# A change to a kernel

A Trainium2 kernel in raw Bass. Each change is traced through the code before it is run; then its result is given, and at the end why.

## The inputs

From the reference program:

~~~python
D_MODEL = 1024
BATCH = 1
SEQ = 2048
DEPTH = 2
BLOCK = 128
MLA_HEADS = 6
MLA_Q_RANK = 192
MLA_KV_RANK = 128
MLA_NOPE = 64
MLA_ROPE = 32
MLA_V = 64
DIFF_HEADS = 4
DIFF_QK = 32
DIFF_V = 64
SWA_HEADS = 6
SWA_KV_HEADS = 2
SWA_DIM = 64
WINDOW = 128
W_MLA = MLA_HEADS * MLA_V
W_DIFF = DIFF_HEADS * DIFF_V
W_SWA = SWA_HEADS * SWA_DIM
D_MIX = W_MLA + W_DIFF + W_SWA
IN_SIZES = (MLA_Q_RANK, MLA_KV_RANK, MLA_ROPE,
            DIFF_HEADS * 2 * DIFF_QK, DIFF_HEADS * 2 * DIFF_QK, W_DIFF,
            W_SWA, SWA_KV_HEADS * SWA_DIM, SWA_KV_HEADS * SWA_DIM,
            D_MIX)
D_IN = sum(IN_SIZES)
REL_BUCKETS = 32
REL_MAX_DIST = 128
BIAS_HEADS = DIFF_HEADS + SWA_HEADS
ROPE_THETA = 10000.0
DEEPNORM_ALPHA = (2 * DEPTH) ** 0.25
DEEPNORM_BETA = (8 * DEPTH) ** -0.25
kernel_name = "hymba_style_mla_diff_swa_encoder"
_drawn_inputs = setup_inputs
def setup_inputs(seed: int = 0) -> dict:
    key = jax.random.key(seed)
    ks = jax.random.split(key, 14)
    f32 = jnp.float32
    nrm = lambda k, shape, sc: jax.random.normal(k, shape, f32) * sc
    return {
        "x": nrm(ks[0], (BATCH, SEQ, D_MODEL), 1.0),
        "w_in": nrm(ks[1], (DEPTH, D_MODEL, D_IN), D_MODEL ** -0.5),
        "mla_q_norm": 1.0 + nrm(ks[2], (DEPTH, MLA_Q_RANK), 0.02),
        "mla_kv_norm": 1.0 + nrm(ks[3], (DEPTH, MLA_KV_RANK), 0.02),
        "mla_w_uq": nrm(ks[4], (DEPTH, MLA_Q_RANK, MLA_HEADS * (MLA_NOPE + MLA_ROPE)), MLA_Q_RANK ** -0.5),
        "mla_w_ukv": nrm(ks[5], (DEPTH, MLA_KV_RANK, MLA_HEADS * (MLA_NOPE + MLA_V)), MLA_KV_RANK ** -0.5),
        "diff_lambda": nrm(ks[6], (DEPTH, 4, DIFF_QK), 0.1),
        "diff_subln": 1.0 + nrm(ks[7], (DEPTH, DIFF_V), 0.02),
        "swa_sink": nrm(ks[8], (DEPTH, SWA_HEADS), 0.5),
        "rel_bias": nrm(ks[9], (REL_BUCKETS, BIAS_HEADS), 0.3),
        "w_out": nrm(ks[10], (DEPTH, D_MIX, D_MODEL), DEEPNORM_BETA * D_MIX ** -0.5),
        "ln_g": 1.0 + nrm(ks[11], (DEPTH, D_MODEL), 0.02),
        "ln_b": nrm(ks[12], (DEPTH, D_MODEL), 0.02),
    }
def setup_inputs(seed=0):
    import zlib
    import numpy as np
    out = dict(_drawn_inputs(seed))
    spreads = {}
    factors = {'mla_q_norm': 8.0,
     'mla_kv_norm': 8.0,
     'mla_w_uq': 3.834,
     'mla_w_ukv': 3.647,
     'diff_lambda': 8.0,
     'diff_subln': 8.0,
     'swa_sink': 64.0,
     'rel_bias': 4.791}
    for name, (base, spread) in spreads.items():
        noise = np.random.default_rng([zlib.crc32(name.encode()), seed]).standard_normal(out[name].shape)
        drawn = base * np.exp(spread * noise) if base else spread * noise
        out[name] = __import__('jax').numpy.asarray(drawn.astype(out[name].dtype))
    for name, factor in factors.items():
        out[name] = (out[name] * factor).astype(out[name].dtype)
    return out
~~~

## The kernel

This version passes the check below. Parts that the changes do not touch are left out, as marked.

~~~python
import math
from contextlib import ExitStack
import numpy as np
import concourse.bass as bass
from concourse import mybir
ALU = mybir.AluOpType
ACT = mybir.ActivationFunctionType
F32 = mybir.dt.float32
F32R = mybir.dt.float32r
AX = mybir.AxisListType
ds = bass.ds
DEPTH = 2
SEQ = 2048
D = 1024
P = 128
KD = D // P
NB = SEQ // P
CH = 512
NCH = SEQ // CH
MLA_HEADS, Q_RANK, KV_RANK, NOPE, ROPE, DV = 6, 192, 128, 64, 32, 64
DIFF_HEADS, DIFF_QK = 4, 32
SWA_HEADS, SWA_KV, SWA_DIM, WINDOW = 6, 2, 64, 128
GRP = SWA_HEADS // SWA_KV
D_MIX = (MLA_HEADS + DIFF_HEADS + SWA_HEADS) * DV
REL_BUCKETS, REL_MAX_DIST = 32, 128
# ... lines 26 to 32 left out
N_RAW, N_SPLIT = 8, 8
N_TILES = N_RAW + N_SPLIT
V_HEADS = MLA_HEADS + DIFF_HEADS + SWA_KV
REL_W = 4 * P - 1
# ... lines 37 to 41 left out
O_ROWS, SUMS = 4, 4
def lam_init(layer):
    return 0.8 - 0.6 * math.exp(-0.3 * layer)
def build(nc, x, w_in, w_lat, w_val, q_norm, kv_norm, w_uq, w_uk, w_uv, lam_vecs, subln, sink, rel_bias,
          w_out, ln_g, ln_b, c_ident, c_rope, c_rope_tok, c_onehot, c_window, c_sides, c_blocks, c_rows,
          c_scales, c_pairs, out):
    dram = lambda name, shape: nc.dram_tensor(name, shape, F32).ap()
    rel_d = dram("rel_d", (BIAS_HEADS, REL_W))
    skew_d = dram("skew_d", (BIAS_HEADS, P * REL_W))
    band_d = dram("band_d", (DIFF_HEADS, 2, P, 3 * P))
    band_f_d = dram("band_f_d", (SWA_HEADS, P, 3 * P))
    side_d = dram("side_d", (DIFF_HEADS, 32, SEQ))
    block_d = dram("block_d", (32, SEQ))
    raw_d = dram("raw_d", (N_RAW, P, SEQ))
    split_d = dram("split_d", (2, N_SPLIT * P, SEQ))
    mq_d = dram("mq_d", (MLA_HEADS, 2, NOPE + ROPE, SEQ))
    mk_d = dram("mk_d", (MLA_HEADS, 2, NOPE, SEQ))
    kr_d = dram("kr_d", (2, ROPE, SEQ))
    v_d = dram("v_d", (V_HEADS, P, NB, DV))
    o_d = dram("o_d", (D_MIX, SEQ))
    x1_d = dram("x1_d", (SEQ, D))
    with ExitStack() as top:
        ident = top.enter_context(nc.sbuf_tensor("ident", [P, P], F32))
        ident_r = top.enter_context(nc.sbuf_tensor("ident_r", [P, P], F32R))
        ones = top.enter_context(nc.sbuf_tensor("ones", [P, P], F32))
        psum = top.enter_context(nc.psum_tensor("psum", [P, 8, 512], F32))
        totals = top.enter_context(nc.sbuf_tensor("totals", [P, 2, NB, DIFF_HEADS], F32))
        shared = (nc, top, ident, ident_r, ones, psum)
        y_late = nc.alloc_semaphore("y_late")
        tiles = carried_tiles(nc, top)
        over, handed = top.enter_context(ExitStack()), None
        for layer in range(DEPTH):
            src = x if layer == 0 else x1_d
            dst = out if layer == DEPTH - 1 else x1_d
            tables = (rel_bias, c_onehot, c_window, c_sides, c_blocks, c_rows, c_scales,
                      rel_d, skew_d, band_f_d) if layer == 0 else None
            with ExitStack() as ahead:
                carry = tiles, carried_semaphores(nc, layer, ahead)
                input_projection(shared, layer, carry, handed, y_late, c_ident, src, w_in, w_lat, w_val, q_norm, kv_norm, w_uq, w_uk,
                                 w_uv, c_rope, c_rope_tok, raw_d, split_d, mq_d, mk_d, kr_d, v_d)
# ... lines 82 to 90 stand in the diff
def stage(shared, name):
    nc = shared[0]
    ctx = ExitStack()
    used = []
    def sem(n):
        used.append(nc.alloc_semaphore(f"{name}_{n}"))
        return used[-1]
# ... lines 98 to 101 left out
    sb = lambda n, shape, dt=F32: ctx.enter_context(nc.sbuf_tensor(f"{name}_{n}", shape, dt))
    two = lambda n: [sem(f"{n}{b}") for b in range(2)]
    return ctx, sb, sem, two
def carried_tiles(nc, top):
    sb = lambda n, shape, dt=F32: top.enter_context(nc.sbuf_tensor(f"carry_{n}", shape, dt))
    GROUP = 3 * P
    weights = sb("weights", [P, 4 * KD * GROUP], F32R)
    firsts = sb("firsts", [P, 4 * SEQ], F32R)
    rows = sb("rows", [P, NB * DV + 2 * CH])
    pair = rows[:, NB * DV:NB * DV + 2 * CH].rearrange("p (a n) -> p a n", a=2)
    ups = sb("ups", [P, 2 * MLA_HEADS * (NOPE + 2 * ROPE)], F32R)
    part = lambda t, n, size: t[:, n * size:(n + 1) * size]
    tokens = [part(weights, n, KD * GROUP).rearrange("p (k n) -> p k n", n=GROUP) for n in range(4)]
    latent = [part(weights, n, SEQ) for n in range(6)]
    maps = lambda t, n: part(t, n, 2 * SEQ).rearrange("p (m n) -> p m n", n=SEQ)
    return {
# ... lines 118 to 121 left out
        "band_odd": weights[:, 4 * SEQ:4 * SEQ + 6 * P].rearrange("p (a n) -> p a n", a=2),
        "x_lo": firsts[:, :].rearrange("p (k n) -> p k n", n=SEQ // 2),
        "q_op": maps(firsts, 0), "k_op": maps(firsts, 1),
        "x_rows": rows[:, 0:NB * DV], "v_op": rows[:, 0:NB * DV].rearrange("p (b d) -> p b d", d=DV),
# ... lines 126 to 128 left out
        "keys": part(firsts, 0, 2 * SEQ).rearrange("p (h n) -> p h n", n=SEQ),
        "keys_lo": part(firsts, 1, 2 * SEQ).rearrange("p (h n) -> p h n", n=SEQ),
        "w_hi": weights[:, 0:KD * D].rearrange("p (k n) -> p k n", n=D),
        "z_hi": weights[:, KD * D:KD * D + 4 * KD * P].rearrange("p (b k n) -> p b k n", b=2, n=2 * P),
        "w_lo": firsts[:, :].rearrange("p (k n) -> p k n", n=D),
        "uq_hi": ups[:, :].rearrange("p (b n) -> p b n", b=2),
        "band": ups[:, 0:6 * P].rearrange("p (a n) -> p a n", a=2),
        "m_rows": ups[0:SEQ // 2 // P, 6 * P:8 * P].rearrange("p (b n) -> p b n", b=2),
        "vecs": sb("vecs", [P, 4, DIFF_QK]),
        "sinks": sb("sinks", [P, SWA_HEADS]),
        "first_band": rows[:, NB * DV:NB * DV + 4 * 2 * P].rearrange("p (h n) -> p h n", h=4),
        "row_max": sb("row_max", [P, 2, SEQ // 2 // P, NCH]),
        "neg_max": sb("neg_max", [P, 2, SEQ // 2 // P]),
    }
# ... lines 143 to 148 stand in the diff
        nc.clear_and_free_semaphores(list(sems.values()))
        nc.all_engine_barrier()
    ahead.callback(clear)
    return sems
def load_latent_leads(sp, h, q_a, k_a, loaded, mq_d, mk_d, kr_d):
    inc = lambda dst, src: sp.dma_start(dst.bitcast(F32), src).then_inc(loaded, 16)
# ... lines 155 to 170 left out
def input_projection(shared, layer, carry, handed, y_late, c_ident, x, w_in, w_lat, w_val, q_norm, kv_norm, w_uq, w_uk, w_uv, c_rope, c_rope_tok,
                     raw_d, split_d, mq_d, mk_d, kr_d, v_d):
    nc, top, ident, ident_r, ones, psum = shared
    ctx, sb, sem, two = stage(shared, f"in{layer}")
# ... lines 175 to 181 left out
    WSLOTS, SLOTS = 2, 3
# ... lines 183 to 223 left out
    carry, carry_sems = carry
    x_lo, x_rows, wl_hi, wl_lo, wv_hi, wv_lo, rot_a, rot_b, uq_hi = (
        carry[n] for n in ("x_lo", "x_rows", "wl_hi", "wl_lo", "wv_hi", "wv_lo", "rot_a", "rot_b", "uq_hi"))
    q_a, k_a, q_b, k_b, q_rest, k_rest, row_max, neg_max, m_rows = (
        carry[n] for n in ("q_a", "k_a", "q_b", "k_b", "q_rest", "k_rest", "row_max", "neg_max", "m_rows"))
    a_loaded, s_loaded, m_loaded, rest_loaded, ones_in_place, swept, maxed, negated, m_turned, m_copied = (
        carry_sems[n] for n in ("a_loaded", "s_loaded", "m_loaded", "rest_loaded", "ones_set", "swept", "maxed",
                                "negated", "m_turned", "m_copied"))
    with ctx:
# ... lines 233 to 257 left out
        GROUPS = [(wl_hi, wl_lo, w_lat, 0, 0), (wl_hi, wl_lo, w_lat, 1, 1), (wv_hi, wv_lo, w_val, 0, 2),
# ... lines 259 to 311 left out
        with nc.Block() as block:
            @block.sync
            def _(sp):
# ... lines 315 to 363 left out
                def store_tile(g):
# ... lines 365 to 373 left out
                    sp.dma_start(split_d[0, rows, at], out[:, s, :]).then_inc(out_stored[s], 16)
                    sp.wait_ge(tile_lo, split_count(g))
                    s = slot_of["low", g]
                    sp.dma_start(split_d[1, rows, at], out[:, s, :]).then_inc(out_stored[s], 16)
# ... lines 378 to 619 left out
            def _(act):
# ... lines 621 to 675 left out
                for hf in range(2):
# ... lines 677 to 711 left out
                    for t in range(N_TILES):
# ... lines 713 to 717 left out
                        if hf == 1 and t == SWEPT_AT:
# ... lines 719 to 721 left out
                            for a in range(2):
                                row = a * NOPE + ROPE
# ... lines 724 to 861 left out
def load_diff_head(sp, h, q_op, k_op, v_op, band, loaded, v_loaded, split_d, v_d, band_d, side_d, block_d):
    inc = lambda dst, src: sp.dma_start(dst.bitcast(F32), src).then_inc(loaded, 16)
    for m in range(2):
        row = h * (2 * DIFF_QK) + m * DIFF_QK
# ... lines 866 to 875 left out
def latent_attention(shared, layer, tables, carry, lam_vecs, split_d, band_d, side_d, block_d,
                     mq_d, mk_d, kr_d, v_d, o_d):
    nc, top, ident, ident_r, ones, psum = shared
    ctx, sb, sem, two = stage(shared, f"mla{layer}")
    K, H = NOPE + ROPE, MLA_HEADS
    HALF = SEQ // 2
    UNITS, STEPS = 2 * H, 2 * H * NB
    QB = HALF // P
    LEAD, LAG, RING = 4, 2, 6
    S0, A0, PV, AUX = 0, 4, 6, 7
# ... lines 886 to 888 left out
    carry, carry_sems = carry
    o_out, q_rest, k_rest, row_max, neg_max, m_rows = (
        carry[n] for n in ("o_out", "q_rest", "k_rest", "row_max", "neg_max", "m_rows"))
    o_stored = [carry_sems[f"o_stored{b}"] for b in range(2)]
    swept, maxed, negated, m_turned, m_copied = (
        carry_sems[n] for n in ("swept", "maxed", "negated", "m_turned", "m_copied"))
    with ctx:
        q_a, k_a, q_b, k_b = ([carry[n], sb(n, [P, SEQ], F32R)] for n in ("q_a", "k_a", "q_b", "k_b"))
        v_op = sb("v_op", [P, 2, NB, DV])
# ... lines 898 to 902 left out
        scored, exped, pool_added, pv_done, pv_copied, z_psum, o_ready = (
# ... lines 904 to 934 left out
        with nc.Block() as block:
            @block.sync
            def _(sp):
# ... lines 938 to 961 left out
                if tables:
# ... lines 963 to 969 left out
                    for h in range(BIAS_HEADS):
                        row = skew_d[h, P - 1:P - 1 + P * (REL_W - 1)].rearrange("(p n) -> p n", p=P)
                        sp.dma_start(tiles[:, h, :], row[:, 0:3 * P]).then_inc(toeplitz, 16)
                for u in range(UNITS):
# ... lines 974 to 987 left out
                    if u == LAST - 3:
# ... lines 989 to 994 left out
                        sp.dma_start(carry["vecs"][:, :, :], lam_vecs[layer:layer + 1].rearrange("o a n -> o (a n)")
                                     .partition_broadcast(P)).then_inc(carry_sems["lam_loaded"], 16)
            @block.tensor
            def _(pe):
# ... lines 999 to 1008 left out
                def turn_max(u):
                    pe.wait_ge(negated, u + 1)
                    if u >= 2:
                        pe.wait_ge(o_ready, PIECES * (u - 1))
# ... lines 1013 to 1029 left out
                def rest(s):
                    u, kb = s // NB, s % NB
                    h, c = u // 2, u % 2
                    if kb == 0:
                        pe.wait_ge(m_loaded[u % 2], 32 * (u // 2 + 1))
                        if s == 0:
                            pe.wait_ge(carry_sems["ones_set"], 2)
                            pe.wait_ge(carry_sems["rest_loaded"], 32)
# ... lines 1038 to 1042 left out
                def product(s):
# ... lines 1044 to 1054 left out
                    last.then_inc(pv_done, 1)
                def total(u):
# ... lines 1057 to 1059 left out
                    if u >= 1:
                        pe.wait_ge(o_ready, PIECES * u)
# ... lines 1062 to 1090 left out
            def _(act):
                def shift(u):
                    act.wait_ge(m_turned, u + 1)
                    nc.scalar.activation(m_rows[:, u % 2, :], psum[0:QB, AUX, 0:P], ACT.Copy).then_inc(m_copied, 1)
                    act.wait_ge(m_copied, u + 1)
                    h, c = u // 2, u % 2
                    for a in range(2):
                        row = a * NOPE + ROPE
# ... lines 1099 to 1101 left out
                def raw_out(u):
                    act.wait_ge(pv_done, NB * (u + 1))
                    if u >= 2:
                        act.wait_ge(o_ready, PIECES * (u - 1))
                    nc.scalar.activation(o_raw[:, u % 2, :], psum[:, PV, :], ACT.Copy).then_inc(pv_copied, 1)
                for s in range(STEPS + LAG + 1):
# ... lines 1108 to 1110 left out
                    if s < STEPS:
                        act.wait_ge(scored, s + 1)
                        if s >= RING:
                            old = s - RING
                            act.wait_ge(pv_done, old + 1)
# ... lines 1116 to 1127 left out
                    if tables and NB <= s < NB + 4 * DIFF_HEADS + 4 and s % 2 == 0:
# ... lines 1129 to 1134 left out
                        nc.scalar.activation(side[:, n % 2, :].rearrange("p (b n) -> p b n", n=P),
                                             src[:, n % 2 * QB:(n % 2 + 1) * QB].unsqueeze(2).broadcast_to([32, QB, P]),
                                             ACT.Copy).then_inc(side_ready, 1)
# ... lines 1138 to 1140 left out
            def _(pool):
                done = 0
                for u in range(UNITS):
# ... lines 1144 to 1147 left out
                    for n, kb in enumerate(range(1, NB)):
# ... lines 1149 to 1153 left out
                        nc.gpsimd.tensor_tensor(acc, start, probs[:, s % RING, mine], ALU.add).then_inc(pool_added, 1)
# ... lines 1155 to 1166 left out
            def _(dve):
# ... lines 1168 to 1178 left out
                def divide(u, piece):
                    at = slice(piece * CH // PIECES, (piece + 1) * CH // PIECES)
                    if piece == 0:
                        dve.wait_ge(z_psum, u + 1)
                        dve.wait_ge(pv_copied, u + 1)
                        if u >= 2:
                            dve.wait_ge(o_stored[u % 2], 32 * (u // 2))
                    nc.vector.reciprocal(psum[:, AUX, at], psum[:, AUX, at]).then_inc(inverted, 1)
                    dve.wait_ge(inverted, PIECES * u + piece + 1)
                    nc.vector.tensor_tensor(o_out[:, u % 2, at], o_raw[:, u % 2, at], psum[:, AUX, at], ALU.mult
                                            ).then_inc(o_ready, 1)
                def divide_last():
                    dve.wait_ge(z_psum, UNITS)
                    dve.wait_ge(pv_copied, UNITS)
                    dve.wait_ge(o_stored[LAST % 2], 32 * (LAST // 2))
                    nc.vector.reciprocal(psum[:, AUX, :], psum[:, AUX, :]).then_inc(inverted, 1)
                    dve.wait_ge(inverted, PIECES * LAST + 1)
                    nc.vector.tensor_tensor(o_out[:, LAST % 2, :], o_raw[:, LAST % 2, :], psum[:, AUX, :], ALU.mult
                                            ).then_inc(o_ready, PIECES)
                def add_last(kb):
# ... lines 1199 to 1207 left out
                    nc.vector.tensor_tensor(acc, start, probs[:, s % RING, CH:HALF], ALU.add).then_inc(dve_added, 1)
                for s in range(STEPS + DRAIN + 2):
# ... lines 1210 to 1223 left out
                    if tables and s == T_AT + 1:
                        dve.wait_ge(t_loaded, 16 * 9)
                        for h in range(DIFF_HEADS):
# ... lines 1227 to 1229 left out
                            nc.vector.scalar_tensor_tensor(far_acc[:, h, :], sides[:, 1, :], far[0:32, 1, h:h + 1],
                                                           far_acc[:, h, :], ALU.mult, ALU.add).then_inc(chain, 1)
                        dve.wait_ge(chain, 2 * DIFF_HEADS)
                        nc.vector.tensor_copy(far_hi[:, :, :], far_acc[:, :, :]).then_inc(chain, 1)
                        dve.wait_ge(chain, 2 * DIFF_HEADS + 1)
                        nc.vector.tensor_scalar(far_acc[:, :, :], far_acc[:, :, :], rows[:, 0:1], None, ALU.mult
                                                ).then_inc(chain, 1)
                        dve.wait_ge(chain, 2 * DIFF_HEADS + 2)
                        nc.vector.scalar_tensor_tensor(side_b[:, :, :], far_hi[:, :, :], rows[:, 1:2], far_acc[:, :, :],
                                                       ALU.mult, ALU.add).then_inc(by_block, 1)
                    if tables and s == 2 * NB:
                        dve.wait_ge(toeplitz, 16 * BIAS_HEADS)
                        for h in range(DIFF_HEADS):
                            for n, side_of in enumerate((slice(0, P), slice(2 * P, 3 * P))):
                                nc.vector.tensor_scalar(tiles[:, h, side_of], tiles[:, h, side_of], far[:, n, h:h + 1],
                                                        None, ALU.subtract).then_inc(centred, 1)
                        dve.wait_ge(centred, 2 * DIFF_HEADS)
# ... lines 1247 to 1253 stand in the diff
    UNITS, GROUPS = H * NB, H * NB // 2
    HALF = SEQ // 2
    SLOTS, TURN, PV = 3, 6, 7
    FILL = 2 * (SLOTS + 1)
    DEEP, DEEP1 = 4, 3
# ... lines 1259 to 1276 stand in the diff
        row_max = sb("row_max", [P, 2, 2])
        part_shift = sb("part_shift", [P, 2, 2])
        shift = sb("shift", [P, 2, 2])
        part = sb("part", [P, DEEP1])
        late = sb("late", [P, UNITS - LATE])
        row_sum = sb("row_sum", [P, 2, 2, 2])
        inv1 = sb("inv1", [P, 2])
# ... lines 1284 to 1295 stand in the diff
        def turn_bank(n, c):
            return 0 if n >= LATE and c % 2 else TURN
        def slot_of(i):
            return i % (SLOTS + 1) if i < FILL else (i - FILL) % SLOTS
        def banks(n, m, half):
            slot = slot_of(4 * n + 2 * m + half)
            return psum[:, 2 * slot:2 * slot + 2, :]
        with nc.Block() as block:
            @block.sync
            def _(sp):
                def load(h):
                    b = h % 2
                    load_diff_head(sp, h, q_op[b], k_op[b], v_op[b], band[b], loaded[b], v_loaded[b], split_d, v_d,
                                   band_d, side_d, block_d)
# ... lines 1310 to 1316 stand in the diff
                    if h + 2 < H:
                        load(h + 2)
                    if h == H - 2:
                        for b in range(2):
                            sp.wait_ge(carry_sems[f"o_stored{b}"], 16 * 2 * MLA_HEADS)
                        sp.dma_start(carry["first_band"][:, :, :], band_f_d[0:4, :, P:3 * P].rearrange("h p n -> p h n")
                                     ).then_inc(carry_sems["first_band"], 16)
                        sp.dma_start(carry["sinks"][:, :], sink[layer:layer + 1, :].partition_broadcast(P)
                                     ).then_inc(carry_sems["first_sinks"], 16)
                        for part in range(2):
                            rows = slice((T_SK - T_DQ) * P, (T_SK - T_DQ) * P + SWA_KV * SWA_DIM)
                            src = split_d[part, rows, :].rearrange("(g d) n -> d g n", d=SWA_DIM)
                            if part == 0:
                                for r in range(2):
                                    sp.dma_start(carry["keys"][r * SWA_DIM:(r + 1) * SWA_DIM].bitcast(F32), src
                                                 ).then_inc(carry_sems["keys_loaded"], 16)
                            else:
                                sp.dma_start(carry["keys_lo"][0:SWA_DIM].bitcast(F32), src
                                             ).then_inc(carry_sems["keys_loaded"], 16)
                            rows = slice((T_SQ - T_DQ) * P, (T_SQ - T_DQ) * P + SWA_HEADS * SWA_DIM)
                            sp.dma_start(carry["queries"][part * SWA_DIM:(part + 1) * SWA_DIM, NCH - 1].bitcast(F32),
                                         split_d[part, rows, 0:CH].rearrange("(h d) n -> d h n", d=SWA_DIM)
                                         ).then_inc(carry_sems["q_loaded"], 16)
                for b in range(2):
                    sp.wait_ge(carry_sems[f"o_stored{b}"], 16 * 2 * MLA_HEADS)
# ... lines 1342 to 1346 left out
            def _(pe):
# ... lines 1348 to 1370 left out
                def turns(n, c):
                    if not 0 <= n < UNITS:
                        return
                    if n < LATE:
                        pe.wait_ge(mixed, 2 * n + c // 2 + 1)
                    elif c < 2:
                        pe.wait_ge(dve_mixed, n - LATE + 1)
                    else:
                        pe.wait_ge(mixed, 2 * LATE + n - LATE + 1)
# ... lines 1380 to 1392 left out
                    last.then_inc(turn_done, 1)
                def products(n, place):
# ... lines 1395 to 1398 left out
                    if chunk == 0 and g >= 1:
                        pe.wait_ge(o_ready, g)
# ... lines 1401 to 1405 left out
                    if chunk == 3:
                        last.then_inc(pv_done, 1)
# ... lines 1408 to 1427 left out
            def _(act):
                def exp(n, m, half):
                    if m == 0:
                        act.wait_ge(shifted, 2 * n + 1)
                        bias = shift[:, n % 2, 0:1]
                        if n >= DEEP:
                            act.wait_ge(turn_done, 4 * (n - DEEP + 1))
                    else:
# ... lines 1436 to 1441 left out
                        if n >= DEEP1:
                            act.wait_ge(mixed, 2 * (n - DEEP1 + 1))
# ... lines 1444 to 1446 left out
                    nc.scalar.activation(dst[:, half * HALF:(half + 1) * HALF].rearrange("p (a n) -> p a n", n=CH),
                                         banks(n, m, half), ACT.Exp, bias=bias,
                                         accum_out=row_sum[:, n % 2, m, half:half + 1]).then_inc(exped, 1)
                def parts(n):
                    act.wait_ge(shifted, 2 * n + 2)
                    nc.scalar.activation(part[:, n % DEEP1:n % DEEP1 + 1], part_shift[:, n % 2, 0:1], ACT.Exp,
                                         bias=shift[:, n % 2, 1:2], scale=-1.0).then_inc(parted, 1)
                def scale(n):
                    act.wait_ge(ratio_ready, n + 1)
                    first = probs1[:, n % DEEP1, HALF:HALF + CH]
                    nc.scalar.activation(first, first, ACT.Copy, scale=ratio[:, n % 2:n % 2 + 1]).then_inc(act_scaled, 1)
                def copy(n, c):
                    if not 0 <= n < UNITS:
                        return
                    act.wait_ge(turn_done, 4 * n + c + 1)
                    if n >= 4:
# ... lines 1463 to 1484 stand in the diff
                    copy(n - LAG, 1)
                    if on:
                        exp(n, 1, 1)
                    copy(n - LAG, 2)
                    if on:
                        parts(n)
                    if 1 <= n <= UNITS:
# ... lines 1492 to 1497 stand in the diff
                    for k, half in enumerate((0, 1) if n < LATE else (1,)):
                        at = slice(half * HALF, (half + 1) * HALF)
                        second = probs1[:, n % DEEP1, at]
                        factor = part[:, n % DEEP1:n % DEEP1 + 1] if half == 0 else 1.0
                        mine = second if half == 0 else probs1[:, n % DEEP1, HALF + CH:SEQ]
# ... lines 1503 to 1508 stand in the diff
                                                ).then_inc(mixed, 1)
                pool.wait_ge(o_ready, (H - 1) * (NB // 2))
                pool.wait_ge(mixed, LATE + UNITS)
                nc.gpsimd.memset(carry["keys_lo"][SWA_DIM:P].bitcast(F32), 0.0).then_inc(carry_sems["zeroed"], 1)
            @block.vector
            def _(dve):
                def maximum(n, m, half):
                    dve.wait_ge(scored, 4 * n + 2 * m + half + 1)
                    if m == 0:
                        nc.vector.tensor_reduce(row_max[:, n % 2, half:half + 1], banks(n, m, half), AX.XY, ALU.max
# ... lines 1519 to 1522 left out
                    nc.vector.tensor_reduce(part_shift[:, n % 2, half:half + 1], banks(n, m, half), AX.XY, ALU.max,
# ... lines 1524 to 1536 left out
                def ratios(n):
# ... lines 1538 to 1541 left out
                    nc.vector.tensor_scalar(totals[:, 0, qb, h:h + 1], row_sum[:, n % 2, 0, 0:1], row_sum[:, n % 2, 0, 1:2],
                                            None, ALU.add).then_inc(summed, 1)
# ... lines 1544 to 1549 left out
                    nc.vector.reciprocal(inv1[:, n % 2:n % 2 + 1], totals[:, 1, qb, h:h + 1]).then_inc(inverted, 1)
                    dve.wait_ge(inverted, n + 1)
                    if n >= 2:
                        dve.wait_ge(times_ratio, 2 * (n - 1))
                        dve.wait_ge(act_scaled, n - 1)
                    nc.vector.tensor_scalar(ratio[:, n % 2:n % 2 + 1], inv1[:, n % 2:n % 2 + 1],
                                            totals[:, 0, qb, h:h + 1], dots[:, 0:1], ALU.mult, ALU.mult
                                            ).then_inc(ratio_ready, 1)
                def copy(n, c):
                    if not 0 <= n < UNITS:
                        return
                    dve.wait_ge(turn_done, 4 * n + c + 1)
                    if n >= 4:
                        dve.wait_ge(pv_done, n // 2 - 1)
                    dst, src = copy_args(n, c)
                    nc.vector.tensor_copy(dst, src).then_inc(dve_copied, 1)
                def mix(n):
# ... lines 1567 to 1571 left out
                                            ).then_inc(late_ready, 1)
                    dve.wait_ge(late_ready, n - LATE + 1)
                    nc.vector.scalar_tensor_tensor(probs[:, n % DEEP, 0:HALF], probs1[:, n % DEEP1, 0:HALF],
                                                   factor, probs[:, n % DEEP, 0:HALF],
                                                   ALU.mult, ALU.add).then_inc(dve_mixed, 1)
                def output(g):
# ... lines 1578 to 1588 stand in the diff
                                            ).then_inc(lam_chain, 1)
                dve.wait_ge(lam_chain, 2)
                nc.vector.tensor_reduce(dots[:, 0:2], prod[:, :, :], AX.X, ALU.add).then_inc(dots_ready, 1)
                dve.wait_ge(dots_exp, 1)
                nc.vector.tensor_tensor(dots[:, 1:2], dots[:, 3:4], dots[:, 2:3], ALU.subtract).then_inc(lam_chain, 1)
                dve.wait_ge(lam_chain, 3)
                nc.vector.tensor_scalar(dots[:, 0:1], dots[:, 1:2], -lam_init(layer), None, ALU.add
# ... lines 1596 to 1616 left out
def early_output(shared, layer, carry, ahead, handed):
# ... lines 1618 to 1620 left out
    sb = lambda n, shape, dt=F32: ahead.enter_context(nc.sbuf_tensor(f"early{layer}_{n}", shape, dt))
    early = {n: carry[0][n] for n in ("queries", "keys", "keys_lo", "w_hi", "w_lo", "z_hi", "o_in", "first_band",
# ... lines 1623 to 1634 left out
    sems = {n: nc.alloc_semaphore(f"early{layer}_{n}") for n in names}
# ... lines 1636 to 1639 left out
    return early, carry[1] | sems
def window_attention(shared, layer, early, split_d, v_d, band_f_d, raw_d, w_out, subln, c_pairs, o_d):
    nc, top, ident, ident_r, ones, psum = shared
    ctx, sb, sem, two = stage(shared, f"win{layer}")
    SQ0 = (T_SQ - T_DQ) * P
    O0 = (MLA_HEADS + DIFF_HEADS) * DV
    RING, TURN0, PV = 5, 5, 7
    H = SWA_HEADS
    DEEP, ROWS = 3, O_ROWS
    CO = 2 * P
    early, shared_sems = early
    queries, k_op, k_lo, o_rows = (early[n] for n in ("queries", "keys", "keys_lo", "o_rows"))
    w_raw, w_hi, w_lo, gate, o_in, z_hi = (early[n] for n in ("w_raw", "w_hi", "w_lo", "gate", "o_in", "z_hi"))
    w_loaded, g_loaded, o_loaded, early_consts = (
        shared_sems[n] for n in ("w_loaded", "g_loaded", "o_loaded", "consts"))
    o_stored = [shared_sems[f"o_stored{b}"] for b in range(ROWS)]
    with ctx:
        v_op = sb("v_op", [P, SWA_KV, NB, DV])
# ... lines 1658 to 1668 left out
        q_loaded = [shared_sems["q_loaded"]] + [sem(f"q_loaded{c}") for c in range(1, NCH)]
# ... lines 1670 to 1672 left out
        denoms, inverted, scaled, turn_done, pv_done, o_ready = (
            sem(n) for n in ("denoms", "inverted", "scaled", "turn_done", "pv_done", "o_ready"))
# ... lines 1675 to 1691 left out
        with nc.Block() as block:
            @block.sync
            def _(sp):
                for h in (4, 5, 0, 1, 2, 3):
                    sp.dma_start(band[:, h, :], band_f_d[h]).then_inc(band_loaded[h], 16)
                for c in range(NCH):
                    at = slice(c * CH, (c + 1) * CH)
                    blocks = slice(c * CH // P, (c + 1) * CH // P)
                    sp.dma_start(v_op[:, :, blocks, :],
                                 v_d[MLA_HEADS + DIFF_HEADS:V_HEADS, :, blocks, :].rearrange("g p b d -> p g b d")
                                 ).then_inc(v_loaded[c], 16)
                    if c:
                        for part in range(2):
# ... lines 1705 to 1710 stand in the diff
                             ).then_inc(g_loaded, 16)
                for d_, s_ in ((early["pairs"][:, :], c_pairs), (early["gain"][:, :], subln[layer])):
                    sp.dma_start(d_, s_).then_inc(early_consts, 16)
                for qb in range(NB):
                    sp.wait_ge(o_ready, qb + 1)
                    at = slice(qb * P, (qb + 1) * P)
                    for g in range(SWA_KV):
                        row = O0 + g * GRP * DV
                        sp.dma_start(o_d[row:row + GRP * DV, at].rearrange("(h d) n -> d h n", d=DV),
                                     o_rows[g * DV:(g + 1) * DV, qb % ROWS]).then_inc(o_stored[qb % ROWS], 16)
# ... lines 1721 to 1731 stand in the diff
                        w = width(qb) * P
                        row = probs[:, qb % DEEP, h, 0:w]
                        nc.gpsimd.tensor_scalar(row, row, inv[:, qb % 2, h:h + 1], 1.0, ALU.mult, ALU.mult
                                                ).then_inc(scaled, 1)
            @block.tensor
            def _(pe):
# ... lines 1738 to 1749 left out
                def turns(qb, i):
# ... lines 1751 to 1758 left out
                    last.then_inc(turn_done, 1)
                def pv(qb):
                    a, z = window(qb)
                    if qb >= 1:
                        pe.wait_ge(o_ready, qb)
# ... lines 1764 to 1771 left out
                    last.then_inc(pv_done, 1)
# ... lines 1773 to 1779 left out
                pe.wait_ge(shared_sems["zeroed"], 1)
                pe.wait_ge(shared_sems["keys_loaded"], 16 * 3)
# ... lines 1782 to 1792 left out
            def _(act):
                def exp(qb, h):
                    u, w = H * qb + h, width(qb) * P
                    act.wait_ge(topped, u + 1)
                    if h == 0 and qb >= DEEP:
                        act.wait_ge(turn_done, first_batch[qb - DEEP + 1])
# ... lines 1799 to 1801 left out
                def sink_term(qb):
                    act.wait_ge(gapped, qb + 1)
                    nc.scalar.activation(sink_exp[:, qb % 2, :], sink_gap[:, qb % 2, :], ACT.Exp).then_inc(sink_exped, 1)
                def copy(qb, i):
                    n, dst, src = copy_args(qb, i)
                    if i == 0 and qb >= 2:
                        act.wait_ge(pv_done, qb - 1)
                    act.wait_ge(turn_done, n + 1)
                    nc.scalar.activation(dst, src, ACT.Copy).then_inc(copied[0], 1)
                def cast(n):
# ... lines 1812 to 1815 left out
                    nc.scalar.activation(w_hi[:, k, :], w_raw[k], ACT.Copy).then_inc(w_cast, 1)
                def high_part(n):
                    a, z = PARTS[n]
                    act.wait_ge(part_gated, n + 1)
                    nc.scalar.activation(z_hi[:, 0, a:z], o_in[:, a:z], ACT.Copy).then_inc(part_hi, 1)
                for n in range(NB + 2):
                    if n == NB:
                        act.wait_ge(o_loaded, 16)
                        act.wait_ge(exped, H * NB)
                        nc.scalar.activation(early["sq"][:, :, :], o_in[:, NORM0:NORM1, :], ACT.Square).then_inc(sq_ready, 1)
# ... lines 1826 to 1839 left out
            def _(dve):
                def tops(qb, h):
# ... lines 1842 to 1849 left out
                    nc.vector.tensor_tensor_reduce(psum[:, u % RING, 0:w], psum[:, u % RING, 0:w],
                                                   bias, -SWA_SCALE, neg_sinks[:, h:h + 1],
                                                   ALU.add, ALU.min, neg_top[:, e, h:h + 1]).then_inc(topped, 1)
# ... lines 1853 to 1865 left out
                def copy(qb, i):
                    n, dst, src = copy_args(qb, i)
                    if i == 1 and qb >= 2:
                        dve.wait_ge(pv_done, qb - 1)
                    dve.wait_ge(turn_done, n + 1)
                    nc.vector.tensor_copy(dst, src).then_inc(copied[1], 1)
                def output(qb):
                    dve.wait_ge(pv_done, qb + 1)
                    if qb >= ROWS:
                        dve.wait_ge(o_stored[qb % ROWS], 16 * SWA_KV * (qb // ROWS))
                    nc.vector.tensor_copy(o_rows[:, qb % ROWS], psum[:, PV, 0:GRP * P].rearrange(
                        "p (h n) -> p h n", n=P)).then_inc(o_ready, 1)
                dve.wait_ge(shared_sems["first_sinks"], 16)
                dve.wait_ge(shared_sems["first_band"], 16)
# ... lines 1880 to 1912 left out
def output_projection(shared, layer, early, y_late, x, w_lat, raw_d, o_d, totals, ln_g, ln_b, dst):
    nc, top, ident, ident_r, ones, psum = shared
    ctx, sb, sem, two = stage(shared, f"out{layer}")
# ... lines 1916 to 1923 left out
    early, shared_sems = early
    w_hi, w_lo, z_hi, pairs, gain = (early[n] for n in ("w_hi", "w_lo", "z_hi", "pairs", "gain"))
    o_stored = [shared_sems[f"o_stored{b}"] for b in range(O_ROWS)]
    with ctx:
# ... lines 1928 to 1960 left out
        with nc.Block() as block:
            @block.sync
            def _(sp):
# ... lines 1964 to 1981 left out
                for b in range(O_ROWS):
                    sp.wait_ge(o_stored[b], 16 * SWA_KV * NB // O_ROWS)
# ... lines 1984 to 2257 left out
def t5_buckets():
    rel = np.arange(-(2 * P - 1), 2 * P)
    half = REL_BUCKETS // 2
# ... lines 2261 to 2338 left out
~~~

## The check

Each version is built for the chip and then run in the instruction-level simulator with its race detector on. The run must end, and the outputs must be finite and agree with the reference within bounds. A version can fail by a data race, a semaphore race, a deadlock, NaN or inf, wrong values, a read of memory that it has not written, or a refusal by the build. The simulator fills memory that was never written with NaN and refuses most reads of bytes that still belong to an earlier tile.

## Change 1, to the kernel above

~~~diff
--- before.py
+++ after.py
@@ -82,9 +82,9 @@
                 over.close()
                 latent_attention(shared, layer, tables, carry, lam_vecs, split_d, band_d, side_d, block_d,
                                  mq_d, mk_d, kr_d, v_d, o_d)
-                diff_attention(shared, layer, carry, sink, split_d, v_d, band_d, band_f_d, side_d, block_d, o_d, totals)
+                handed = over.enter_context(nc.sbuf_tensor(f"handed{layer}", [P, 3, D], F32))
+                diff_attention(shared, layer, carry, sink, split_d, v_d, band_d, band_f_d, side_d, block_d, o_d, totals, handed)
                 with ExitStack() as late:
-                    handed = over.enter_context(nc.sbuf_tensor(f"handed{layer}", [P, 3, D], F32))
                     early = early_output(shared, layer, carry, late, handed)
                     window_attention(shared, layer, early, split_d, v_d, band_f_d, raw_d, w_out, subln, c_pairs, o_d)
                     output_projection(shared, layer, early, y_late, src, w_lat, raw_d, o_d, totals, ln_g, ln_b, dst)
@@ -143,6 +143,7 @@
 def carried_semaphores(nc, layer, ahead):
     names = ["loaded", "v_loaded", "lam_loaded", "o_stored0", "o_stored1", "a_loaded", "s_loaded", "m_loaded",
              "rest_loaded", "ones_set", "swept", "maxed", "negated", "m_turned", "m_copied", "keys_loaded", "q_loaded", "zeroed", "rows_stored0", "rows_stored1",
+             "odd_stored0", "odd_stored1",
              "first_band", "first_sinks"]
     sems = {n: nc.alloc_semaphore(f"carry{layer}_{n}") for n in names}
     def clear():
@@ -1247,7 +1248,7 @@
                         nc.vector.tensor_copy(tiles_hi[:, :, :], tiles[:, 0:DIFF_HEADS, :]).then_inc(tiles_hi_ready, 1)
                     if u == LAST and kb:
                         add_last(kb)
-def diff_attention(shared, layer, carry, sink, split_d, v_d, band_d, band_f_d, side_d, block_d, o_d, totals):
+def diff_attention(shared, layer, carry, sink, split_d, v_d, band_d, band_f_d, side_d, block_d, o_d, totals, handed):
     nc, top, ident, ident_r, ones, psum = shared
     ctx, sb, sem, two = stage(shared, f"diff{layer}")
     H = DIFF_HEADS
@@ -1259,18 +1260,18 @@
     LAG = 2
     DRAIN = 4
     LATE = UNITS - 2
+    ADD_AT = 10
     LOADS = 16 * 14
     carry, carry_sems = carry
     vecs, lam_loaded = carry["vecs"], carry_sems["lam_loaded"]
     with ctx:
         q_op = [carry["q_op"], carry["q_odd"]]
         k_op = [carry["k_op"], carry["k_odd"]]
-        v_op = [carry["v_op"], sb("v_op", [P, NB, DV])]
+        v_op = [carry["v_op"], handed[:, 2, :].rearrange("p (b d) -> p b d", d=DV)]
+        o_head = [sb("o_head", [P, SEQ]), handed[:, 0:2, :].rearrange("p a n -> p (a n)")]
         probs = sb("probs", [P, DEEP, SEQ])
         probs1 = sb("probs1", [P, DEEP1, SEQ])
         turned = sb("turned", [P, 2, NB, 2 * P])
-        o_head = sb("o_head", [DV, 2, SEQ])
-        odd = sb("odd", [DV, 2, 2 * P])
         band = [carry["band"], carry["band_odd"]]
         prod = sb("prod", [P, 2, DIFF_QK])
         dots = sb("dots", [P, 4])
@@ -1284,12 +1285,13 @@
         ratio = sb("ratio", [P, 2])
         loaded, v_loaded = [carry_sems["loaded"], sem("loaded1")], [carry_sems["v_loaded"], sem("v_loaded1")]
         o_stored = [carry_sems[f"rows_stored{b}"] for b in range(2)]
+        odd_stored = [carry_sems[f"odd_stored{b}"] for b in range(2)]
         lam_chain, dots_ready, dots_exp = (sem(n) for n in ("lam_chain", "dots_ready", "dots_exp"))
         scored, maxed, shifted, exped, summed, inverted, ratio_ready = (
             sem(n) for n in ("scored", "maxed", "shifted", "exped", "summed", "inverted", "ratio_ready"))
         parted, act_scaled, late_ready = (sem(n) for n in ("parted", "act_scaled", "late_ready"))
-        times_ratio, mixed, turn_done, pv_done, odd_out, o_ready = (
-            sem(n) for n in ("times_ratio", "mixed", "turn_done", "pv_done", "odd_out", "o_ready"))
+        times_ratio, mixed, turn_done, pv_done, o_ready = (
+            sem(n) for n in ("times_ratio", "mixed", "turn_done", "pv_done", "o_ready"))
         dve_copied, act_copied, dve_mixed = sem("dve_copied"), sem("act_copied"), sem("dve_mixed")
         def copies(n, c):
             return (act_copied, 3 * n + c + 1) if c < 3 else (dve_copied, n + 1)
@@ -1310,7 +1312,7 @@
                 def store(h):
                     b, row = h % 2, (MLA_HEADS + h) * DV
                     sp.wait_ge(o_ready, (h + 1) * (NB // 2))
-                    sp.dma_start(o_d[row:row + DV, :], o_head[:, b, :]).then_inc(o_stored[b], 16)
+                    sp.dma_start(o_d[row:row + DV, :], o_head[b][0:DV, :]).then_inc(o_stored[b], 16)
                 load(1)
                 for h in range(H):
                     store(h)
@@ -1463,22 +1465,11 @@
                         act.wait_ge(pv_done, n // 2 - 1)
                     dst, src = copy_args(n, c)
                     nc.scalar.activation(dst, src, ACT.Copy).then_inc(act_copied, 1)
-                def odd_half(g):
-                    if not 0 <= g < GROUPS:
-                        return
-                    act.wait_ge(pv_done, g + 1)
-                    if g >= 2:
-                        act.wait_ge(o_ready, g - 1)
-                    nc.scalar.activation(odd[:, g % 2, :], psum[DV:P, PV, 0:2 * P], ACT.Copy).then_inc(odd_out, 1)
-                act.wait_ge(dots_ready, 1)
-                nc.scalar.activation(dots[:, 2:4], dots[:, 0:2], ACT.Exp).then_inc(dots_exp, 1)
                 for n in range(UNITS + DRAIN + 2):
                     on = n < UNITS
                     if on:
                         exp(n, 0, 0)
                         exp(n, 0, 1)
-                    if n % 2:
-                        odd_half((n - 5) // 2)
                     copy(n - LAG, 0)
                     if on:
                         exp(n, 1, 0)
@@ -1492,6 +1483,10 @@
                         scale(n - 1)
             @block.gpsimd
             def _(pool):
+                def add_odd(h):
+                    b, row = h % 2, (MLA_HEADS + h) * DV
+                    pool.wait_ge(o_stored[b], 16 * (h // 2 + 1))
+                    pool.dma_start(o_d[row:row + DV, :], o_head[b][DV:P, :], accum_op=ALU.add).then_inc(odd_stored[b], 16)
                 for n in range(UNITS):
                     pool.wait_ge(ratio_ready, n + 1)
                     done = 2 * n if n < LATE else LATE + n
@@ -1503,6 +1498,8 @@
                         nc.gpsimd.tensor_scalar(mine, mine, ratio[:, n % 2:n % 2 + 1], factor, ALU.mult, ALU.mult
                                                 ).then_inc(times_ratio, 1)
                         pool.wait_ge(times_ratio, done + k + 1)
+                        if half == 1 and n % NB == ADD_AT and n >= NB:
+                            add_odd(n // NB - 1)
                         if half == 1:
                             pool.wait_ge(act_scaled, n + 1)
                         nc.gpsimd.tensor_tensor(probs[:, n % DEEP, at], probs[:, n % DEEP, at], second, ALU.add
@@ -1578,11 +1575,10 @@
                     if not 0 <= g < GROUPS:
                         return
                     h, at = g // (NB // 2), g % (NB // 2) * 2 * P
-                    dve.wait_ge(odd_out, g + 1)
+                    dve.wait_ge(pv_done, g + 1)
                     if at == 0 and h >= 2:
-                        dve.wait_ge(o_stored[h % 2], 16 * (h // 2))
-                    nc.vector.tensor_tensor(o_head[:, h % 2, at:at + 2 * P], psum[0:DV, PV, 0:2 * P],
-                                            odd[:, g % 2, :], ALU.add).then_inc(o_ready, 1)
+                        dve.wait_ge(odd_stored[h % 2], 16 * (h // 2))
+                    nc.vector.tensor_copy(o_head[h % 2][:, at:at + 2 * P], psum[:, PV, 0:2 * P]).then_inc(o_ready, 1)
                 dve.wait_ge(lam_loaded, 16)
                 for a in range(2):
                     nc.vector.tensor_tensor(prod[:, a, :], vecs[:, 2 * a, :], vecs[:, 2 * a + 1, :], ALU.mult
@@ -1705,6 +1701,8 @@
                             src = split_d[part, SQ0:SQ0 + H * SWA_DIM, at].rearrange("(h d) n -> d h n", d=SWA_DIM)
                             sp.dma_start(queries[part * SWA_DIM:(part + 1) * SWA_DIM, c - 1].bitcast(F32), src
                                          ).then_inc(q_loaded[c], 16)
+                for b in range(2):
+                    sp.wait_ge(shared_sems[f"odd_stored{b}"], 16 * DIFF_HEADS // 2)
                 for k in range(KD):
                     sp.dma_start(w_raw[k], w_out[layer, k * P:(k + 1) * P, :]).then_inc(w_loaded, 16)
                 sp.dma_start(gate[:, :, :], raw_d[T_GATE:N_RAW, :, 0:CO].rearrange("k p n -> p k n")
@@ -1721,11 +1719,14 @@
                     if qb == 3:
                         for b in range(2):
                             sp.wait_ge(o_stored[b], 16 * SWA_KV)
-                        for b in range(2):
-                            sp.wait_ge(shared_sems[f"rows_stored{b}"], 16 * DIFF_HEADS // 2)
                         sp.dma_start(o_in[:, :, :], o_d[:, 0:CO].rearrange("(k p) n -> p k n", p=P)).then_inc(o_loaded, 16)
             @block.gpsimd
             def _(pool):
+                h = DIFF_HEADS - 1
+                row = (MLA_HEADS + h) * DV
+                pool.wait_ge(shared_sems[f"rows_stored{h % 2}"], 16 * (h // 2 + 1))
+                pool.dma_start(o_d[row:row + DV, :], early["handed"][DV:P, 0:2, :].rearrange("p a n -> p (a n)"), accum_op=ALU.add
+                               ).then_inc(shared_sems[f"odd_stored{h % 2}"], 16)
                 for qb in range(NB):
                     pool.wait_ge(inverted, qb + 1)
                     for h in range(H):
~~~

### Trace

**Step 1. The hunks, in order.**
- `build`: `handed` ([P, 3, D] F32) is allocated before `diff_attention` and passed in.
- `carried_semaphores`: adds `odd_stored0`, `odd_stored1`.
- `diff_attention` signature: adds `handed`.
- Tiles: `ADD_AT = 10`; `v_op[1]` becomes `handed[:, 2, :]`; `o_head` becomes a list of a new [P, SEQ] tile and `handed[:, 0:2, :]`; old `o_head` and `odd` go.
- Semaphores: `odd_stored` is bound, `odd_out` is dropped.
- `store(h)`: source becomes `o_head[b][0:DV, :]`.
- ScalarE block: `odd_half` and its call go; the two lines `act.wait_ge(dots_ready, 1)` and the `ACT.Exp` on `dots[:, 2:4]` with `.then_inc(dots_exp, 1)` go as well.
- Pool block: `add_odd(h)`, an accumulating DMA into `o_d`, called at `n % NB == ADD_AT`.
- DVE `output(g)`: waits on `pv_done` and `odd_stored`, copies all 128 partitions of bank PV.
- `window_attention` sync: waits on `odd_stored{b}` before the `w_raw` loads.
- `window_attention` sync at `qb == 3`: the `rows_stored` waits go.
- `window_attention` pool: accumulating DMA for head 3 from `early["handed"]`.

**Step 2. The removed ScalarE block and what goes with it.** Removed waits: `pv_done >= g + 1`, `o_ready >= g - 1` (both inside `odd_half`) and `dots_ready >= 1`. Removed increments: `odd_out` and `dots_exp`. `odd_out` loses its waiter in the same diff, since `dve.wait_ge(odd_out, g + 1)` is replaced. `dots_exp` keeps its waiter. The DVE prologue still reads:

- `tensor_reduce(dots[:, 0:2], ...).then_inc(dots_ready, 1)`
- `dve.wait_ge(dots_exp, 1)`
- `tensor_tensor(dots[:, 1:2], dots[:, 3:4], dots[:, 2:3], ALU.subtract)`

Does any other line increment `dots_exp`? It is a stage semaphore made by `sem(n) for n in ("lam_chain", "dots_ready", "dots_exp")`. No `+` line of the diff names it. In the passing version the wait asks for 1 and the removed activation supplied that 1. It also wrote `dots[:, 2:4]`, the operand that the wait protects. A second increment elsewhere would have let the wait pass without that write, so the passing code has the removed line as the only producer. After the change `dots_exp` stays at 0.

**Step 3. Where VectorE stops.** The order on the DVE queue is `wait lam_loaded`, two products into `prod` (`lam_chain` reaches 2), the reduce (`dots_ready` reaches 1), then the wait on `dots_exp`. The Trainium skill, page "PSUM — Partial Sum Buffer", states that the VectorE queue is strict FIFO, so nothing behind that wait runs. The subtract that would read the unwritten `dots[:, 2:4]` lies behind it, so no unwritten read and no NaN arises there. The loop that calls `maximum`, `ratios` and `output` is in the omitted lines 1596 to 1616, after this prologue.

**Step 4. The other engines follow.**
- ScalarE: the first instruction is now `exp(0, 0, 0)`, with `act.wait_ge(shifted, 1)`. The increment of `shifted` is in omitted lines; `shift` derives from `row_max`, which only the DVE `maximum` is shown to write.
- Pool: `pool.wait_ge(ratio_ready, 1)` needs DVE `ratios(0)`, which is never reached.
- Sync: `load(1)` is issued, then `store(0)` waits for `o_ready >= 8`, incremented only by DVE `output`.
- TensorE: `turns(0, 0)` waits for `mixed >= 1`, which comes from Pool.

Sync, Pool, TensorE and VectorE are each held by a printed wait, so the block of layer 0 cannot end on any schedule.

**Step 5. What runs before the stop: the allocation of `handed`.** `over.close()` frees the previous `handed` before `latent_attention`. The new one is entered on `over` before the `diff` stage opens its tiles and stays until the next `over.close()`. Bytes per partition during `diff_attention`: added `handed` 12288 and `o_head` 8192, total 20480. Removed are `v_op` 4096, old `o_head` 2 × 2048 × 4 = 16384 and `odd` 2 × 256 × 4 = 2048, total 22528. The stage shrinks by 2048 bytes. In the later stages `handed` is still allocated before the `early` tiles, so their use is unchanged.

**Step 6. What runs before the stop: `load(1)`.** It writes head 1's values into `handed[:, 2, :]`, viewed as [P, 16, 64] = 1024 elements, matching `NB × DV`. This is a write by DMA into a tile allocated after `latent_attention` has closed its stage; the stage's exit lines 98 to 101 are left out. The first reader is TensorE in `products`, whose waits on `v_loaded` are in omitted lines. The DMA is the first access under that name, so it is not a read of stale bytes.

**Step 7. Build legality of new operands.** `handed[:, 0:2, :]` flattens two adjacent rows of 1024 into 2048 contiguous elements. The Trainium skill, page "DMA: Bandwidth & Descriptors", ties accumulation during a DMA to the GpSimd queue, and both `accum_op=ALU.add` transfers are issued by `pool`. Source [64, 2048] F32 matches destination `o_d[row:row + DV, :]`. The DVE copy reads one PSUM operand and writes F32 to SBUF, which is legal. The key `early["handed"]` would be set in omitted lines 1623 to 1634; `early_output` receives `handed` as an argument, and the printed lines do not decide more.

**Step 8. The new ordering, had the block run.** `add_odd` fires at n = 26, 42, 58 for h = 0, 1, 2. The waits are `o_stored[0] >= 16`, `o_stored[1] >= 16`, `o_stored[0] >= 32`, so each accumulate follows the completed plain store of the same rows. The same DMA page demands exactly this wait beside an accumulating transfer. `output(16)` (h = 2) waits for `odd_stored[0] >= 16`, issued at n = 26. `output(24)` (h = 3) waits for `odd_stored[1] >= 16`, issued at n = 42. Both cover the plain store too, through the pool wait. Bank PV: DVE reads after `pv_done >= g + 1`, and TensorE rewrites after `o_ready >= g`, so ScalarE's removal leaves it guarded.

**Step 9. The window stage, had it been reached.** Pool waits for `rows_stored1 >= 32` (heads 1 and 3), then adds head 3's odd half. `odd_stored0` reaches 32 from heads 0 and 2, `odd_stored1` reaches 32 from heads 1 and 3, equal to `16 * DIFF_HEADS // 2`. These sync waits precede the `w_raw` loads and the `o_in` load from `o_d`, and they imply the removed `rows_stored` waits. The counts agree.

**Step 10. Weighing.** The space, the operand rules and the new `odd_stored` counts close on printed lines. The one fault found is certain on every schedule: `dve.wait_ge(dots_exp, 1)` has lost its only increment, and it stands in the prologue of `diff_attention` in layer 0, before any `add_odd` or `output` runs. The unwritten read of `dots[:, 2:4]` is behind that wait and is not reached. The residual risk is an earlier refusal by the build over the unseen `early["handed"]` key. The run is expected to stop in a deadlock.

Verdict before the run: it deadlocks (chance of passing: 2 in 100).

### Result

The version deadlocked.

~~~text
DeadlockException: Deadlock detected!
simulate(): machine quiescent with 57 timeline(s) still parked — deadlock:
  core 0 I-10245: parked on SemWait { wait: SyncWait { sync_type: semaphore, id: 144, ant_name: Some("diff0_o_ready"), wait_mode: sem_ge_imm, wait_value: Some(8), wait_reg: None }, receive_overhead_ns: 0 }
  core 0 I-10312: parked on SemWait { wait: SyncWait { sync_type: semaphore, id: 133, ant_name: Some("diff0_exped"), wait_mode: sem_ge_imm, wait_value: Some(1), wait_reg: None }, receive_overhead_ns: 29 }
~~~

## Trying a fix

Steps 2 to 4 found it. VectorE stops at `dve.wait_ge(dots_exp, 1)`, so `output` never feeds `diff0_o_ready`, where `store(0)` wants 8, and no `shifted` lets ScalarE raise `diff0_exped` to 1. The repair restores the two prologue lines removed along with `odd_half`.

~~~diff
--- before.py
+++ after.py
@@ -1466,4 +1466,6 @@
                     dst, src = copy_args(n, c)
                     nc.scalar.activation(dst, src, ACT.Copy).then_inc(act_copied, 1)
+                act.wait_ge(dots_ready, 1)
+                nc.scalar.activation(dots[:, 2:4], dots[:, 0:2], ACT.Exp).then_inc(dots_exp, 1)
                 for n in range(UNITS + DRAIN + 2):
                     on = n < UNITS
~~~

The restored activation waits for the reduce, writes `dots[:, 2:4]` and raises `dots_exp` to 1, as in the passing version, so the VectorE prologue can finish. The accumulating transfers, the `odd_stored` counts and the reuse of `handed` now run for the first time. Their printed waits add up, but the `early` dictionary and the accesses to `handed` in later stages stand partly in left-out lines, so a hidden second fault remains possible. Chance of passing: 77 in 100.

The patched version passed the check.

The run confirms that the block of `diff_attention` ends and the outputs agree; the patched version was not run on a chip. The patch cures the fault: producer and operand write return, and the change gives up nothing. That `shifted` was missing rests on left-out lines. The forecast has the reuse of `handed` "run for the first time", but `load(1)`, which writes `handed[:, 2, :]`, was issued before the parked `store(0)`.

## Why change 1 failed

A wait for a count that its semaphore does not yet hold needs an increment that reaches its count. The rule comes from the code: `dve.wait_ge(dots_exp, 1)` guards the subtract's read of `dots[:, 2:4]`. Before the change the ScalarE activation supplied both the increment and the data. A chip would hang too (not run): the Trainium skill, page "Debugging Trainium Hangs", lists unsatisfiable semaphore waits as a cause of hangs.

The trace in hindsight. Step 2 decided it. Its claim of a sole producer was inferred across left-out lines, and its argument was too strong: in the passing version a second increment of `dots_exp` would be safe if it were ordered after the wait, or after the increment that the wait counted. The message prints two of the 57 parked timelines and neither names `dots_exp`; restoring its producer let the run end.

Step 3 placed the VectorE loop in omitted lines, and step 4 took the source of `shifted` from them; the parked waits agree but do not name either. Step 4's TensorE stop at `mixed` is not one of the two waits that the message prints, and TensorE may have parked earlier.

The doubt over `early["handed"]` is settled: the kernel built. The patched version keeps the `odd_stored` counts of steps 8 and 9 unchanged, and its run passed with them.

To carry over. When a diff removes a block from an engine's stream, list every `then_inc` that goes with it and search for a surviving `wait_ge` on each such semaphore; lines next to the intended removal can be deleted with it.
